# A change to a kernel

A Trainium2 kernel in Tile for eight cores. Each change is traced through the code before it is run; then its result is given, and at the end why.

## The inputs

From the reference program:

~~~python
D_MODEL = 1024
BATCH = 1
SEQ = 512
DEPTH = 2
N_MIXERS = 2
N_CONV = (DEPTH + 1) // 2
N_ATTN = DEPTH // 2
CONV_WIDTH = 31
N_HEADS = 16
HEAD_DIM = D_MODEL // N_HEADS
BLOCK_Q = 128
PEER_HEADS = 8
PEER_DQ = 256
PEER_DQH = PEER_DQ // 2
N_KEYS = 128
N_EXPERTS = N_KEYS * N_KEYS
PEER_TOPK = 16
PEER_CHUNK = 128
ADA_CHUNKS = 6
EPS = 1e-6
kernel_name = 'hybrid_conv_stickbreak_peer_adaln'
_drawn_inputs = setup_float32
def setup_float32(seed: int = 0) -> dict:
    key = jax.random.key(0)
    ks = jax.random.split(key, 24)
    D = D_MODEL
    n = jax.random.normal
    f = jnp.float32
    inv = D ** -0.5
    return {
        'x': n(ks[0], (BATCH, SEQ, D), f),
        'c': n(ks[1], (BATCH, D), f),
        'ada_w': n(ks[2], (DEPTH, D, ADA_CHUNKS * D), f) * (0.5 * inv),
        'ada_b': n(ks[3], (DEPTH, ADA_CHUNKS * D), f) * 0.01,
        'norm_mix_g': 1.0 + 0.02 * n(ks[4], (DEPTH, D), f),
        'norm_ffn_g': 1.0 + 0.02 * n(ks[5], (DEPTH, D), f),
        'cv_w_in': n(ks[6], (N_CONV, D, 2 * D), f) * inv,
        'cv_b_in': n(ks[7], (N_CONV, 2 * D), f) * 0.01,
        'cv_w_dw': n(ks[8], (N_CONV, CONV_WIDTH, D), f) * CONV_WIDTH ** -0.5,
        'cv_b_dw': n(ks[9], (N_CONV, D), f) * 0.01,
        'cv_ln_g': 1.0 + 0.02 * n(ks[10], (N_CONV, D), f),
        'cv_ln_b': n(ks[11], (N_CONV, D), f) * 0.01,
        'cv_w_out': n(ks[12], (N_CONV, D, D), f) * inv,
        'cv_b_out': n(ks[13], (N_CONV, D), f) * 0.01,
        'sb_w_qkv': n(ks[14], (N_ATTN, D, 3 * N_HEADS * HEAD_DIM), f) * inv,
        'sb_w_o': n(ks[15], (N_ATTN, N_HEADS * HEAD_DIM, D), f) * (N_HEADS * HEAD_DIM) ** -0.5,
        'pk_w_q': n(ks[16], (DEPTH, D, PEER_HEADS * PEER_DQ), f) * inv,
        'pk_keys': n(ks[17], (DEPTH, PEER_HEADS, 2, N_KEYS, PEER_DQH), f) * PEER_DQH ** -0.5,
        'pk_u': n(ks[18], (DEPTH, N_EXPERTS, D), f) * inv,
        'pk_v': n(ks[19], (DEPTH, N_EXPERTS, D), f),
        'final_g': 1.0 + 0.02 * n(ks[20], (D,), f),
    }
def setup_float32(seed=0):
    import zlib
    import numpy as np
    out = dict(_drawn_inputs(seed))
    spreads = {}
    factors = {'norm_mix_g': 2.736,
     'cv_b_in': 4.221,
     'cv_b_dw': 3.205,
     'cv_ln_g': 2.922,
     'cv_ln_b': 4.126,
     'cv_b_out': 3.014,
     'final_g': 2.939}
    for name, (base, spread) in spreads.items():
        noise = np.random.default_rng([zlib.crc32(name.encode()), seed]).standard_normal(out[name].shape)
        drawn = base * np.exp(spread * noise) if base else spread * noise
        out[name] = __import__('jax').numpy.asarray(drawn.astype(out[name].dtype))
    for name, factor in factors.items():
        out[name] = (out[name] * factor).astype(out[name].dtype)
    return out
def setup_inputs():
    return {k: jnp.asarray(v).astype(jnp.bfloat16) for k, v in setup_float32(0).items()}
~~~

## The kernel

This version passes the check below.

~~~python
from concourse import mybir
import concourse.bass as bass
BF = mybir.dt.bfloat16
F16 = mybir.dt.float16
F32 = mybir.dt.float32
I32 = mybir.dt.int32
ALU = mybir.AluOpType
ACTF = mybir.ActivationFunctionType
AX = mybir.AxisListType
ET = mybir.EngineType
S8 = ("core_a", "core_b", "hbm")
GROUPS = [list(range(8))]
EPS = 1e-6
NEG = -3.0e38
SYNC = mybir.DependencyInfo(mybir.DependencyClass.Sync, mybir.DependencyReason.DATA)
def input_shard_spec():
    return {
        "c": (None, S8),
        "ada_w": (None, S8, None),
        "cv_w_dw": (None, None, S8),
        "cv_b_dw": (None, S8),
        "pk_w_q": (None, None, S8),
        "pk_keys": (None, S8, None, None, None),
        "pk_u": (None, S8, None),
        "pk_v": (None, S8, None),
    }
def kernel(tc, ins, outs):
    nc = tc.nc
    out = outs[0]
    V, A, P, T, SP = nc.vector, nc.scalar, nc.gpsimd, nc.tensor, nc.sync
    pid = SP.partition_id()
    with (
        tc.sbuf_pool(name="c", bufs=1) as cp,
        tc.sbuf_pool(name="big", bufs=1) as big,
        tc.psum_pool(name="psum", bufs=8) as pp,
    ):
        def psum(dt=F32, n=None):
            return pp.tile([128, n or (512 if dt == F32 else 1024)], dt, name="ps", tag="ps")
        def exchange(dst, src, **kw):
            with tc.collective(replica_groups=GROUPS, shared_outs=[dst], sems=1) as cc:
                inc = cc.remote_dma_broadcast_einops(dst, src, remote_sem=cc.sems[0], **kw)
                cc.wait_inc(cc.sems[0], inc, acquire=[dst], expected_ns=2500)
        def bc(ap, shape, axis):
            return ap.unsqueeze(axis).to_broadcast(shape)
        flight = []
        def load(out_, in_, depth=2):
            i = SP.dma_start(out=out_, in_=in_)
            if len(flight) >= depth:
                tc.add_manual_dep(i.ins, flight[-depth].ins.name, SYNC, reason="bound the loads in flight")
            flight.append(i)
            return i
        vg = cp.tile([32, 128], BF, name="vg")
        vr = cp.tile([34, 128], BF, name="vr")
        vw = cp.tile([32, 128], BF, name="vw")
        cT = cp.tile([128, 1], BF, name="cT")
        def rows(ap):
            return ap.rearrange("(r q) -> r q", q=128)
        A.dma_start(out=cT[:], in_=ins["c"][0, :].rearrange("(p o) -> p o", o=1))
        A.dma_start(out=vw[0:31, :], in_=ins["cv_w_dw"][0])
        A.dma_start(out=vw[31:32, :], in_=ins["cv_b_dw"][0:1, :])
        csig = cp.tile([128, 1], F32, name="csig")
        adab = cp.tile([96, 128], BF, name="adab")
        with tc.manual_schedule(engines={ET.Activation}):
            A.activation(csig[:], cT[:], ACTF.Sigmoid)
            A.dma_start(out=adab[:], in_=ins["ada_b"].rearrange("l (r q) -> (l r) q", q=128))
            A.dma_start(out=vg[0:16, :], in_=ins["norm_mix_g"].rearrange("l (r q) -> (l r) q", q=128))
            A.dma_start(out=vg[16:32, :], in_=ins["norm_ffn_g"].rearrange("l (r q) -> (l r) q", q=128))
        ada = [big.tile([128, 6144], BF, name=f"ada{l}", offset=81920 + 12288 * l) for l in range(2)]
        def load_ada(l, *parts):
            for i in parts:
                load(ada[l][:, 1024 * i:1024 * i + 1024], ins["ada_w"][l, :, 1024 * i:1024 * i + 1024], depth=3)
        xt = [cp.tile([128, 2, 1024], BF, name=f"xt{h}", tag="ob", bufs=2) for h in range(2)]
        win = big.tile([128, 8, 256], BF, name="win", offset=24576)
        xs = [big.tile([32, 1024], BF, name=f"xs{h}", offset=28672 + 2048 * h) for h in range(2)]
        for h in range(2):
            for i in range(2):
                load(xt[h][:, i, :], ins["x"][0, 256 * h + 128 * i:256 * h + 128 * i + 128, :], depth=3)
            if h == 0:
                load_ada(0, 0, 1)
                SP.dma_start(out=vr[32:34, :], in_=ins["cv_b_in"][0].rearrange("(g q) -> g q", q=1024)[:, bass.ds(pid * 128, 128)])
                for g in (1, 0):
                    for k in (0, 4):
                        load(win[:, k:k + 4, 128 * g:128 * g + 128], ins["cv_w_in"][0, 128 * k:128 * k + 512, bass.ds(pid * 128 + 1024 * g, 128)].rearrange("(k p) f -> p k f", p=128), depth=3)
                for (r0, v) in ((0, ins["cv_ln_g"][0, :]), (8, ins["cv_ln_b"][0, :]), (16, ins["cv_b_out"][0, :]), (24, ins["final_g"][:])):
                    SP.dma_start(out=vr[r0:r0 + 8, :], in_=rows(v))
        load_ada(0, 2, 3, 4, 5)
        wo, wq, kn, nat, vt, UT = {}, {}, {}, {}, {}, {}
        RA, RB = 0, 32768
        def load_wo(m, src):
            wo[m] = big.tile([128, 8, 1024], BF, name=f"wo{m}", offset=65536)
            for k in range(8):
                load(wo[m][:, k, :], src[128 * k:128 * k + 128, :], depth=2 if m else 3)
        def load_routing(l):
            wq[l] = cp.tile([128, 8, 256], BF, name="wq")
            for k in (0, 4):
                load(wq[l][:, k:k + 4, :], ins["pk_w_q"][l, 128 * k:128 * k + 512, :].rearrange("(k p) f -> p k f", p=128))
            kn[l] = cp.tile([128, 2, 128], BF, name="kn")
            load(kn[l][:], ins["pk_keys"][l, 0].rearrange("c n d -> n c d"))
        def load_u(l, *tiles):
            for a in tiles:
                nat[l, a] = big.tile([128, 1024], BF, name=f"nat{l}{a}", offset=(RA if l else RB) + 2048 * a)
                load(nat[l, a][:], ins["pk_u"][l, 128 * a:128 * a + 128, :], depth=2 if l else 3)
        def load_v(l):
            for a in range(16):
                vt[l, a] = big.tile([128, 1024], BF, name=f"vt{l}{a}", offset=(RA if l else RB) + 2048 * a)
                load(vt[l, a][:], ins["pk_v"][l, 128 * a:128 * a + 128, :])
        for h in range(2):
            load(xs[h][:], ins["x"][0, bass.ds(pid * 32 + 256 * h, 32), :], depth=3)
        load_u(0, 0)
        load_wo(0, ins["cv_w_out"][0])
        load_u(0, 1, 2, 3, 4)
        load_routing(0)
        load_u(0, *range(5, 16))
        load_ada(1, *range(6))
        onesf = cp.tile([128, 128], F32, name="onesf")
        P.memset(onesf[:], 1.0)
        id16 = cp.tile([128, 128], F16, name="id16")
        P.affine_select(out=id16[:], in_=onesf[:], pattern=[[-1, 128]], compare_op=ALU.is_equal, fill=0.0, base=0, channel_multiplier=1)
        idb = cp.tile([128, 128], BF, name="idb")
        V.tensor_copy(idb[:], id16[:])
        mean16 = cp.tile([128, 128], F16, name="mean16")
        V.memset(mean16[:], 1.0 / 1024.0)
        meanb = cp.tile([128, 128], BF, name="meanb")
        V.memset(meanb[:], 1.0 / 1024.0)
        u = cp.tile([128, 544], F16, name="u")
        V.memset(u[:, 0:32], 0.0)
        ca = cp.tile([128, 1], F16, name="ca")
        va = cp.tile([128, 128], F32, name="va")
        vc = cp.tile([128, 34], F32, name="vc")
        vwc = cp.tile([128, 32], F32, name="vwc")
        gmix = [va[:, 8 * l:8 * l + 8] for l in range(2)]
        gffn = [va[:, 16 + 8 * l:24 + 8 * l] for l in range(2)]
        lng, lnb, bout, fing = vc[:, 0:8], vc[:, 8:16], vc[:, 16:24], vc[:, 24:32]
        bin0, bin1, wdw, bdw = vc[:, 32:33], vc[:, 33:34], vwc[:, 0:31], vwc[:, 31:32]
        SH = [128, 8, 32]
        def flat(ap):
            return ap.rearrange("p a b -> p (a b)")
        def rsqrt(y, v, n):
            t = cp.tile([128, n], F32, name=f"nt{n}", tag=f"nt{n}", bufs=2)
            w = cp.tile([128, n], F32, name=f"nw{n}", tag=f"nw{n}", bufs=2)
            V.tensor_scalar(out=y.bitcast(I32), in0=v.bitcast(I32), scalar1=-0.5, scalar2=1597463007.0, op0=ALU.mult, op1=ALU.add)
            V.tensor_tensor(out=t[:], in0=y, in1=y, op=ALU.mult)
            V.tensor_scalar(out=y, in0=y, scalar1=0.37480021, scalar2=None, op0=ALU.mult)
            V.tensor_tensor(out=t[:], in0=t[:], in1=v, op=ALU.mult)
            V.scalar_tensor_tensor(out=w[:], in0=t[:], scalar=-3.337006270686025, in1=t[:], op0=ALU.add, op1=ALU.mult)
            V.scalar_tensor_tensor(out=y, in0=w[:], scalar=5.005098142192727, in1=y, op0=ALU.add, op1=ALU.mult)
        M = [None, None]
        msums = {}
        def mod_sums(l, j0, j1, i0=None, i1=None):
            i0, i1 = (j0, j1) if i0 is None else (i0, i1)
            pm = psum()
            if (l, j0) not in msums:
                msums[l, j0] = cp.tile([128, 8 * (j1 - j0)], F32, name=f"ms{l}{j0}")
            for b in range(8 * i0, 8 * i1):
                T.matmul(pm[:, b:b + 1], ada[l][:, 128 * b:128 * b + 128], ca[:], start=b == 8 * i0, stop=True, skip_group_check=True)
            (V.tensor_copy if j0 else A.copy)(msums[l, j0][:, 8 * (i0 - j0):8 * (i1 - j0)], pm[:, 8 * i0:8 * i1])
        def mod_send(l, j0, j1):
            mg = cp.tile([128, 8, 8 * (j1 - j0)], F32, name=f"mg{l}{j0}", tag="mg")
            exchange(mg[:], msums[l, j0][:], repeat="R p j -> S p R j")
            msums[l, j0] = mg
        def mod_use(l, j0, j1):
            mg = msums[l, j0]
            if j0 == 0:
                M[l] = cp.tile([128, 6, 8], F32, name=f"m{l}")
            m = M[l][:, j0:j1, :]
            V.tensor_reduce(out=flat(m), in_=mg[:].rearrange("p r j -> p j r"), axis=AX.X, op=ALU.add)
            V.tensor_tensor(out=flat(m), in0=flat(m), in1=va[:, 32 + 48 * l + 8 * j0:32 + 48 * l + 8 * j1], op=ALU.add)
            for (j, g) in ((1, gmix[l]), (4, gffn[l])):
                if j0 <= j < j1:
                    V.scalar_tensor_tensor(out=M[l][:, j, :], in0=M[l][:, j, :], scalar=1.0, in1=g, op0=ALU.add, op1=ALU.mult)
        def mod(l, name):
            return M[l][:, ("b1", "a1", "g1", "b2", "a2", "g2").index(name), :]
        kT = {}
        def transpose_keys(l):
            kT[l] = cp.tile([128, 2, 128], BF, name="kT")
            ps = psum(BF)
            for c in range(2):
                T.transpose(ps[:, 128 * c:128 * c + 128], kn[l][:, c, :], idb[:])
            V.tensor_copy(flat(kT[l][:]), ps[:, 0:256])
        def transpose_u(l, *tiles):
            for a in tiles:
                UT[l, a] = big.tile([128, 1024], BF, name=f"UT{l}{a}", offset=(RB if l else RA) + 2048 * a)
                ps = psum(BF)
                for c in range(8):
                    T.transpose(ps[:, 128 * c:128 * c + 128], nat[l, a][:, 128 * c:128 * c + 128], idb[:])
                eng = V.tensor_copy if a in ((0, 1, 3, 4, 9, 11, 13, 15) if l else (2, 5, 8)) else A.copy
                eng(UT[l, a][:], ps[:])
        def rstd_of(h, sqb):
            pv = psum()
            for k in range(8):
                T.matmul(pv[:, 0:32], meanb[:], sqb[:, k, :], start=k == 0, stop=k == 7)
            ve = cp.tile([128, 32], F32, name=f"ve{h}")
            V.tensor_scalar(out=ve[:], in0=pv[:, 0:32], scalar1=EPS, scalar2=None, op0=ALU.add)
            rs = cp.tile([128, 32], F32, name=f"rs{h}")
            rsqrt(rs[:], ve[:], 32)
            return rs
        xres = [cp.tile(SH, F32, name=f"xres{h}") for h in range(2)]
        sqx = [cp.tile(SH, BF, name=f"sqx{h}") for h in range(2)]
        xa = [cp.tile(SH, F32, name=f"xa{h}") for h in range(2)]
        hall = [None, None]
        def residual(h, pz, g, j0, j1, square=None):
            n = j1 - j0
            d = cp.tile([128, 8, 32], F32, name=f"dres{h}")
            V.tensor_tensor(out=d[:, j0:j1, :], in0=pz[:, 0:32 * n].rearrange("p (a b) -> p a b", b=32), in1=bc(g[:, j0:j1], [128, n, 32], 2), op=ALU.mult)
            V.tensor_tensor(out=xres[h][:, j0:j1, :], in0=xres[h][:, j0:j1, :], in1=d[:, j0:j1, :], op=ALU.add)
            if square is A:
                A.activation(flat(sqx[h][:, j0:j1, :]), flat(xres[h][:, j0:j1, :]), ACTF.Square)
            else:
                V.tensor_tensor(out=sqx[h][:, j0:j1, :], in0=xres[h][:, j0:j1, :], in1=xres[h][:, j0:j1, :], op=ALU.mult)
        def project_residual(h, src, w, g1, square=None):
            pj = psum()
            for j in range(8):
                for k in range(8):
                    T.matmul(pj[:, 32 * j:32 * j + 32], w[:, k, 128 * j:128 * j + 128], src[:, k, :], start=k == 0, stop=k == 7)
            residual(h, pj, g1, 0, 8, square)
        def normed_gather(h, a, b, mid=None):
            V.tensor_tensor(out=xa[h][:], in0=xres[h][:], in1=bc(a, SH, 2), op=ALU.mult)
            if mid:
                mid()
            r = rstd_of(h, sqx[h])
            V.tensor_tensor(out=xa[h][:], in0=xa[h][:], in1=bc(r[:], SH, 1), op=ALU.mult)
            hm = cp.tile(SH, F16, name=f"hm{h}")
            V.tensor_tensor(out=hm[:], in0=xa[h][:], in1=bc(b, SH, 2), op=ALU.add)
            t = cp.tile([128, 8, 256], F16, name=f"hall{h}")
            exchange(t[:], flat(hm[:]), repeat="R p f -> S p R f")
            v = t[:].rearrange("p r (c t) -> p r c t", t=32)
            hall[h] = lambda c: v[:, :, c, :]
        ssq = cp.tile([128, 4], F32, name="ssq")
        rst = cp.tile([128, 4], F32, name="rst")
        xn = [cp.tile([128, 2, 1024], F16, name=f"xn{h}", tag="oa", bufs=2) for h in range(2)]
        xT = [big.tile([128, 8, 256], F16, name=f"xT{h}", offset=16384 + 4096 * h) for h in range(2)]
        diag = big.tile([128, 31, 128], BF, name="diag", offset=106496)
        gb = cp.tile([128, 8], F32, name="gb")
        def conv_norm(h):
            junk = [cp.tile([128, 1024], F16, name="junk", tag="gs", bufs=2) for _ in range(2)]
            s = ssq[:, 2 * h:2 * h + 2]
            A.activation(junk[0][:], xt[h][:, 0, :], ACTF.Square, accum_out=s[:, 0:1])
            V.tensor_tensor_reduce(out=junk[1][:], in0=xt[h][:, 1, :], in1=xt[h][:, 1, :], scale=1.0, scalar=0.0, op0=ALU.mult, op1=ALU.add, accum_out=s[:, 1:2])
        def conv_rstd(h):
            s = ssq[:, 2 * h:2 * h + 2]
            V.tensor_scalar(out=s, in0=s, scalar1=1.0 / 1024.0, scalar2=EPS, op0=ALU.mult, op1=ALU.add)
            r = rst[:, 2 * h:2 * h + 2]
            rsqrt(r, s, 2)
        def conv_scale(h):
            r = rst[:, 2 * h:2 * h + 2]
            for i in range(2):
                V.tensor_scalar(out=xn[h][:, i, :], in0=xt[h][:, i, :], scalar1=r[:, i:i + 1], scalar2=None, op0=ALU.mult)
        xp = {}
        def conv_transpose(h):
            for (c0, c1) in ((0, 4), (4, 7), (7, 8)):
                ps = psum(F16)
                xp[h, c0] = ps
                for c in range(c0, c1):
                    for i in range(2):
                        T.transpose(ps[:, 256 * (c - c0) + 128 * i:256 * (c - c0) + 128 * i + 128], xn[h][:, i, 128 * c:128 * c + 128], id16[:])
        def conv_modulate(h):
            for (c0, c1) in ((4, 7), (0, 4), (7, 8)):
                for c in range(c0, c1):
                    a1, b1 = mod(0, "a1"), mod(0, "b1")
                    pslice = xp[h, c0][:, 256 * (c - c0):256 * (c - c0) + 256]
                    if c0 == 4:
                        A.activation(xT[h][:, c, :], pslice, ACTF.Identity, bias=b1[:, c:c + 1], scale=a1[:, c:c + 1])
                    else:
                        V.tensor_scalar(out=xT[h][:, c, :], in0=pslice, scalar1=a1[:, c:c + 1], scalar2=b1[:, c:c + 1], op0=ALU.mult, op1=ALU.add)
        def conv_in(h, mid=None):
            pga = psum()
            for g in (1, 0):
                if g == 0 and mid:
                    mid()
                for n1, k in enumerate((0, 4, 1, 5, 2, 3, 6, 7)):
                    T.matmul(pga[:, 256 * g:256 * g + 256], win[:, k, 128 * g:128 * g + 128], xT[h][:, k, :], start=n1 == 0, stop=n1 == 7)
            sg = cp.tile([128, 256], F32, name=f"dres{h}")
            A.activation(sg[:], pga[:, 256:512], ACTF.Sigmoid, bias=bin1)
            V.scalar_tensor_tensor(out=u[:, 32 + 256 * h:288 + 256 * h], in0=pga[:, 0:256], scalar=bin0, in1=sg[:], op0=ALU.add, op1=ALU.mult)
        cvr = {}
        dw = {}
        def conv_dw(h, k0=0, k1=31):
            if k0 == 0:
                dw[h] = psum()
            pc = dw[h]
            for k in range(k0, k1):
                T.matmul(pc[:, 0:256], diag[:, k, :], u[:, 256 * h + 2 + k:256 * h + 258 + k], start=k == 0, stop=k == 30)
            if k1 < 31:
                return
            cvs = cp.tile([128, 256], F16, name=f"cvs{h}")
            A.activation(cvs[:], pc[:, 0:256], ACTF.Identity, bias=bdw)
            cvr[h] = cp.tile(SH, F16, name=f"cvr{h}")
            exchange(cvr[h][:], cvs[:].rearrange("p (s t) -> p s t", t=32), rearrange="R p S f -> S p R f")
        xsT = {}
        def conv_residual_in(h):
            ps = psum(BF)
            xsT[h] = ps
            for k in range(8):
                T.transpose(ps[:, 32 * k:32 * k + 32], xs[h][:, 128 * k:128 * k + 128], idb[0:32, 0:32])
        def conv_residual_add(h):
            ps = xsT[h]
            V.tensor_tensor(out=xres[h][:], in0=ps[:, 0:256].rearrange("p (a b) -> p a b", b=32), in1=bc(gb[:], SH, 2), op=ALU.add)
        xc, yh = {}, {}
        def conv_ln_mean(h):
            pmu = psum()
            for k in range(8):
                T.matmul(pmu[:, 0:32], mean16[:], cvr[h][:, k, :], start=k == 0, stop=k == 7)
            xc[h] = xa[h]
            V.tensor_tensor(out=xc[h][:], in0=cvr[h][:], in1=bc(pmu[:, 0:32], SH, 1), op=ALU.subtract)
            A.activation(flat(sqx[h][:]), flat(xc[h][:]), ACTF.Square)
            V.tensor_tensor(out=xc[h][:], in0=xc[h][:], in1=bc(lng, SH, 2), op=ALU.mult)
        def conv_ln_norm(h):
            rs = rstd_of(h, sqx[h])
            V.tensor_tensor(out=xc[h][:], in0=xc[h][:], in1=bc(rs[:], SH, 1), op=ALU.mult)
        def conv_ln_act(h):
            V.tensor_tensor(out=xc[h][:], in0=xc[h][:], in1=bc(lnb, SH, 2), op=ALU.add)
            ysg = cp.tile(SH, F32, name=f"dres{h}")
            A.activation(flat(ysg[:]), flat(xc[h][:]), ACTF.Sigmoid)
            yh[h] = cp.tile(SH, F16, name=f"hm{h}")
            V.tensor_tensor(out=yh[h][:], in0=xc[h][:], in1=ysg[:], op=ALU.mult)
        iota7 = cp.tile([128, 128], I32, name="iota7")
        code = cp.tile([128, 2, 69], I32, name="code")
        iotan = cp.tile([128, 128, 16], F16, name="iotan")
        nones = cp.tile([128, 128], F16, name="nones")
        ntri = cp.tile([128, 128], F16, name="ntri")
        cmask = cp.tile([128, 128], F16, name="cmask")
        nmask = cp.tile([128, 128], F16, name="nmask")
        def late_constants():
            P.iota(iota7[:], pattern=[[1, 128]], base=0, channel_multiplier=0)
            P.iota(code[:, :, 0:32], pattern=[[0, 2], [16, 2], [1, 16]], base=0, channel_multiplier=0)
            P.iota(code[:, :, 32:47], pattern=[[0, 2], [16, 3], [1, 5]], base=32, channel_multiplier=0)
            P.iota(code[:, :, 47:69], pattern=[[0, 2], [16, 11], [1, 2]], base=80, channel_multiplier=0)
            for g in range(4):
                P.iota(iotan[:, 32 * g:32 * g + 32, :], pattern=[[1, 32], [0, 16]], base=32 * g, channel_multiplier=0, allow_small_or_imprecise_dtypes=True)
            P.memset(nones[:], -1.0)
            P.affine_select(out=ntri[:], in_=nones[:], pattern=[[-1, 128]], compare_op=ALU.is_ge, fill=0.0, base=0, channel_multiplier=1)
            P.affine_select(out=cmask[:], in_=onesf[:], pattern=[[1, 128]], compare_op=ALU.is_gt, fill=0.0, base=0, channel_multiplier=-1)
            P.tensor_scalar(out=nmask[:], in0=cmask[:], scalar1=1.0, scalar2=60000.0, op0=ALU.subtract, op1=ALU.mult)
        sk, tops, best, rt, RT, onehot, act, gr, yr = {}, {}, {}, {}, {}, {}, {}, {}, {}
        def scores(l, h, fill):
            pq = psum()
            for c in range(2):
                for k in range(8):
                    T.matmul(pq[:, 256 * c:256 * c + 256], wq[l][:, k, 128 * c:128 * c + 128], hall[h](k), start=k == 0, stop=k == 7)
            qT = cp.tile([128, 2, 256], F16, name=f"qT{h}")
            A.copy(flat(qT[:]), pq[:])
            fill()
            sk[h] = cp.tile([128, 4, 128], F32, name=f"sk{h}")
            pss = psum()
            for i in range(2):
                for c in range(2):
                    T.matmul(pss[:, 256 * i + 128 * c:256 * i + 128 * c + 128], qT[:, c, 128 * i:128 * i + 128], kT[l][:, c, :], start=True, stop=True)
            V.scalar_tensor_tensor(
                out=sk[h][:].bitcast(I32), in0=pss[:].rearrange("p (a b) -> p a b", b=128).bitcast(I32), scalar=-128,
                in1=bc(iota7[:], [128, 4, 128], 1), op0=ALU.bitwise_and, op1=ALU.bitwise_or)
        def choose(l, h):
            tops = cp.tile([128, 2, 2, 16], F32, name=f"tops{h}")
            tv = tops[:].rearrange("p i c k -> p (i c) k")
            for i in range(4):
                V.max(tv[:, i, 0:8], sk[h][:, i, :])
            for i in range(4):
                V.match_replace(out=sk[h][:, i, :], in_to_replace=tv[:, i, 0:8], in_values=sk[h][:, i, :], imm_value=NEG)
            for i in range(4):
                V.max(tv[:, i, 8:16], sk[h][:, i, :])
            cand = cp.tile([128, 2, 69], F32, name=f"cand{h}")
            for (i0, ni, nj, s0) in ((0, 2, 16, 0), (2, 3, 5, 32), (5, 11, 2, 47)):
                shp = [128, 2, ni, nj]
                V.tensor_tensor(
                    out=cand[:, :, s0:s0 + ni * nj].rearrange("p h (i j) -> p h i j", j=nj),
                    in0=bc(tops[:, :, 0, i0:i0 + ni], shp, 3), in1=bc(tops[:, :, 1, 0:nj], shp, 2), op=ALU.add)
            V.scalar_tensor_tensor(out=cand[:].bitcast(I32), in0=cand[:].bitcast(I32), scalar=-256, in1=code[:], op0=ALU.bitwise_and, op1=ALU.bitwise_or)
            best = cp.tile([128, 2, 16], F32, name=f"best{h}")
            ti = cp.tile([128, 2, 2, 16], I32, name=f"ti{h}")
            tif = cp.tile([128, 2, 2, 16], F16, name=f"tif{h}")
            for i in range(2):
                V.max(best[:, i, 0:8], cand[:, i, :])
            V.tensor_scalar(out=ti[:], in0=tops[:].bitcast(I32), scalar1=127, scalar2=None, op0=ALU.bitwise_and)
            for i in range(2):
                V.match_replace(out=cand[:, i, :], in_to_replace=best[:, i, 0:8], in_values=cand[:, i, :], imm_value=NEG)
            V.tensor_copy(tif[:], ti[:])
            for i in range(2):
                V.max(best[:, i, 8:16], cand[:, i, :])
            rt[h] = cp.tile([128, 3, 32], F16, name=f"rt{h}")
            df = cp.tile([128, 2, 16], F32, name=f"df{h}")
            V.tensor_tensor(out=df[:], in0=best[:], in1=best[:, :, 0:1].to_broadcast([128, 2, 16]), op=ALU.subtract)
            ex = cp.tile([128, 2, 16], F32, name=f"ex{h}")
            A.activation(flat(ex[:]), flat(df[:]), ACTF.Exp)
            rk = cp.tile([128, 2, 32], I32, name=f"rk{h}")
            bi = flat(best[:]).bitcast(I32)
            V.tensor_scalar(out=rk[:, 0, :], in0=bi, scalar1=4, scalar2=15, op0=ALU.logical_shift_right, op1=ALU.bitwise_and)
            V.tensor_scalar(out=rk[:, 1, :], in0=bi, scalar1=15, scalar2=None, op0=ALU.bitwise_and)
            rkf = cp.tile([128, 2, 32], F16, name=f"rkf{h}")
            V.tensor_copy(rkf[:], rk[:])
            shp = [128, 2, 16, 16]
            ohr = [cp.tile(shp, F16, name=f"ohr{c}") for c in range(2)]
            for c in range(2):
                V.tensor_tensor(out=ohr[c][:], in0=bc(rkf[:, c, :].rearrange("p (h k) -> p h k", k=16), shp, 2), in1=bc(iotan[:, 0:16, :], shp, 1), op=ALU.is_equal)
            for c in range(2):
                V.tensor_tensor(out=ohr[c][:], in0=ohr[c][:], in1=bc(tif[:, :, c, :], shp, 3), op=ALU.mult)
            zs = cp.tile([128, 2], F32, name=f"zs{h}")
            V.tensor_reduce(out=zs[:], in_=ex[:], axis=AX.X, op=ALU.add)
            for c in range(2):
                with nc.allow_low_precision(reason="sum of one nonzero integer below 128"):
                    V.tensor_reduce(out=rt[h][:, 1 + c, :].rearrange("p (h k) -> p h k", k=16), in_=ohr[c][:].rearrange("p h r k -> p h k r"), axis=AX.X, op=ALU.add)
            rz = cp.tile([128, 2], F32, name=f"rz{h}")
            V.reciprocal(rz[:], zs[:])
            V.tensor_tensor(out=rt[h][:, 0, :].rearrange("p (a b) -> p a b", b=16), in0=ex[:], in1=bc(rz[:], [128, 2, 16], 2), op=ALU.mult)
        def send_choices(l, h):
            pr = psum(F16)
            for v in range(3):
                for i in range(2):
                    T.transpose(pr[0:16, 0:768].rearrange("p (s v t) -> p s v t", v=3, t=32)[:, 4 * i:4 * i + 4, v, :], rt[h][:, v, 16 * i:16 * i + 16], id16[:])
            rs16 = cp.tile([16, 8, 96], F16, name="rs16")
            V.tensor_copy(flat(rs16[:]), pr[0:16, 0:768])
            RT[h] = cp.tile([128, 96], F16, name=f"RT{h}")
            exchange(RT[h][:], rs16[:], rearrange="R k S f -> S (R k) f")
        def onehots(l, h):
            gate, i1v, i2v = RT[h][:, 0:32], RT[h][:, 32:64], RT[h][:, 64:96]
            i1i = cp.tile([128, 2, 32], I32, name="i1i")
            ob = [cp.tile([128, 128, 16], F16, name="ob", tag="ob", bufs=2) for _ in range(2)]
            shp = [128, 128, 16]
            V.tensor_copy(i1i[:, 0, :], i1v)
            V.tensor_tensor(out=ob[0][:], in0=iotan[:], in1=bc(i2v[:, 0:16], shp, 1), op=ALU.is_equal)
            V.tensor_scalar(out=i1i[:, 1, :], in0=i1i[:, 0, :], scalar1=7, scalar2=None, op0=ALU.bitwise_and)
            V.tensor_scalar(out=i1i[:, 0, :], in0=i1i[:, 0, :], scalar1=3, scalar2=None, op0=ALU.logical_shift_right)
            i1f = cp.tile([128, 2, 32], F16, name="i1f")
            V.tensor_copy(i1f[:], i1i[:])
            ohi = cp.tile([128, 16, 32], F16, name="ohi")
            olo = cp.tile([128, 8, 32], F16, name="olo")
            for (t, n, c) in ((ohi, 16, 0), (olo, 8, 1)):
                s4 = [128, n, 2, 16]
                V.tensor_tensor(out=t[:].rearrange("p n (q t) -> p n q t", t=16), in0=bc(iotan[:, 0:n, :], s4, 2), in1=bc(i1f[:, c, :].rearrange("p (q t) -> p q t", t=16), s4, 1), op=ALU.is_equal)
            V.tensor_tensor(out=olo[:], in0=olo[:], in1=bc(gate, [128, 8, 32], 1), op=ALU.mult)
            for p in range(2):
                if p:
                    V.tensor_tensor(out=ob[p][:], in0=iotan[:], in1=bc(i2v[:, 16:32], shp, 1), op=ALU.is_equal)
                oa = cp.tile(shp, F16, name="oa", tag="oa", bufs=2)
                s4 = [128, 16, 8, 16]
                V.tensor_tensor(
                    out=oa[:].rearrange("p (h l) t -> p h l t", l=8),
                    in0=bc(ohi[:, :, 16 * p:16 * p + 16], s4, 2), in1=bc(olo[:, :, 16 * p:16 * p + 16], s4, 1), op=ALU.mult)
                onehot[h, p] = (ob[p], oa)
        def gates(l, h, p):
            ob, oa = onehot[h, p]
            gs = cp.tile([128, 8, 16, 16], F16, name="gs", tag="gs", bufs=2)
            gsv = gs[:].rearrange("p r i t -> p (r i) t")
            for q4 in range(4):
                pgm = psum()
                for tt in range(4):
                    t = 4 * q4 + tt
                    T.matmul(pgm[:, 128 * tt:128 * tt + 128], ob[:, :, t], oa[:, :, t], start=True, stop=True)
                A.copy(gsv[:, :, 4 * q4:4 * q4 + 4], pgm[:].rearrange("p (t i) -> p i t", i=128))
            if p == 0:
                gr[h] = big.tile([128, 2, 8, 16, 16], F16, name=f"gr{l}{h}", offset=98304 + 8192 * h)
            exchange(gr[h][:, p].rearrange("p r i t -> p r (i t)"), gs[:].rearrange("p r i t -> p r (i t)"), rearrange="R p S f -> S p R f")
        def expert_in(l, h, p):
            if p == 0:
                act[h] = big.tile([128, 16, 256], F16, name=f"act{l}{h}", offset=81920 + 8192 * h)
            pu = psum()
            for b in range(2):
                for c in range(8):
                    T.matmul(pu[:, 256 * b:256 * b + 256], UT[l, 2 * p + b][:, 128 * c:128 * c + 128], hall[h](c), start=c == 0, stop=c == 7)
            A.activation(flat(act[h][:, 2 * p:2 * p + 2, :]), pu[:], ACTF.Gelu)
        def weigh(l, h):
            for a in range(0, 16, 2):
                for b in range(2):
                    av = act[h][:, a + b, :].rearrange("p (s q t) -> p s q t", q=2, t=16)
                    V.tensor_tensor(out=av, in0=av, in1=gr[h][:, :, :, a + b, :].rearrange("p q s t -> p s q t"), op=ALU.mult)
        def expert_out(l, h, j, n, last):
            yp = yr[h, "out"] if (h, "out") in yr else None
            if yp is None:
                yp = cp.tile([128, 8, 4, 32], F16, name="yp", tag=f"yp{h}")
                yr[h, "out"], yr[h, "j0"] = yp, j
            j0 = yr[h, "j0"]
            pv = psum()
            for b in range(n):
                for a in range(16):
                    T.matmul(pv[:, 256 * b:256 * b + 256], vt[l, a][:, 128 * (j + b):128 * (j + b) + 128], act[h][:, a, :], start=a == 0, stop=a == 15)
            eng = A.copy if j in ((0, 2, 6) if h == 0 else (2, 3, 6, 7)) else V.tensor_copy
            eng(yp[:, :, j - j0:j - j0 + n, :].rearrange("p s j t -> p j s t"), pv[:, 0:256 * n].rearrange("p (j s t) -> p j s t", s=8, t=32))
            if last:
                m = j + n - j0
                t = cp.tile([128, 8, 32 * m], F16, name=f"yr{h}", tag=f"yr{h}", bufs=2)
                exchange(t[:], yp[:, :, 0:m, :].rearrange("p s j t -> p s (j t)"), rearrange="R p S f -> S p R f")
                yr[h, "in", j0] = (t, m)
                del yr[h, "out"]
        def reduce_out(l, h, j0):
            t, m = yr[h, "in", j0]
            pz = psum()
            for r in range(8):
                T.matmul(pz[:, 0:32 * m], id16[:], t[:, r, :], start=r == 0, stop=r == 7)
            residual(h, pz, mod(l, "g2"), j0, j0 + m)
        qk, vv, zt, spt, et = {}, {}, {}, {}, {}
        wqkv = cp.tile([128, 8, 384], BF, name="wqkv")
        attn_off = [98304]
        def attn_tile(cols, name):
            t = big.tile([128, cols], F16, name=name, offset=attn_off[0])
            attn_off[0] += 2 * cols
            return t
        def attn_qkv(h):
            pq = psum()
            for s in range(2):
                for k in range(8):
                    T.matmul(pq[:, 256 * s:256 * s + 256], wqkv[:, k, 128 * s:128 * s + 128], hall[h](k), start=k == 0, stop=k == 7)
            qk[h] = attn_tile(512, f"qk{h}")
            A.mul(qk[h][:, 0:256], pq[:, 0:256], 0.125)
            V.tensor_copy(qk[h][:, 256:512], pq[:, 256:512])
            pv = psum()
            for k in range(8):
                T.matmul(pv[:, 0:256], wqkv[:, k, 256:384], hall[h](k), start=k == 0, stop=k == 7)
            vT = cp.tile([128, 256], F16, name="vT")
            A.copy(vT[:], pv[:, 0:256])
            pt = psum(F16)
            for i in range(2):
                T.transpose(pt[:, 128 * i:128 * i + 128], vT[:, 128 * i:128 * i + 128], id16[:])
            vv[h] = attn_tile(256, f"vv{h}")
            V.tensor_copy(vv[h][:], pt[:, 0:256])
        def blocks(h):
            own = [(2 * h, 0, 256, 0), (2 * h + 1, 256, 128, 128)]
            return [own] if h == 0 else [[(0, 0, 256, 0), (1, 256, 256, 0)], own]
        def attn_scores(h, hd):
            lo = 64 * hd
            for b, bl in enumerate(blocks(h)):
                z = psum()
                zt[h, hd, b] = z
                w = bl[-1][1] + bl[-1][2]
                for (s, c0, n, t0) in bl:
                    T.matmul(z[:, c0:c0 + n], qk[s // 2][lo:lo + 64, 256 + 128 * (s % 2):384 + 128 * (s % 2)], qk[h][lo:lo + 64, t0:t0 + n], start=c0 == 0, stop=True, skip_group_check=True)
                sp = attn_tile(w, f"sp{h}{hd}{b}")
                spt[h, hd, b] = sp
                A.activation(sp[:], z[:, 0:w], ACTF.Softplus)
                if w == 384:
                    dg = sp[:].rearrange("p (a b) -> p a b", b=128)[:, 0:3:2, :]
                    V.tensor_tensor(out=dg, in0=dg, in1=bc(cmask[:], [128, 2, 128], 1), op=ALU.mult)
        def attn_sums(h, hd):
            flatb = [(b, x) for b, bl in enumerate(blocks(h)) for x in bl]
            for n1, (b, (s, c0, n, t0)) in enumerate(flatb):
                z = zt[h, hd, b]
                own = s >= 2 * h
                if own:
                    T.matmul(z[:, c0:c0 + 128], id16[:], nmask[:], start=False, stop=False, skip_group_check=True)
                for (b2, (s2, c2, n2, t2)) in flatb[n1:]:
                    T.matmul(z[:, c0 + t2 - t0:c0 + n], (ntri if s2 == s else nones)[:], spt[h, hd, b2][:, c2:c2 + n2], start=False, stop=s2 == 2 * h + 1, skip_group_check=True)
            for b, bl in enumerate(blocks(h)):
                w = bl[-1][1] + bl[-1][2]
                e = attn_tile(w, f"e{h}{hd}{b}")
                et[h, hd, b] = e
                A.activation(e[:], zt[h, hd, b][:, 0:w], ACTF.Exp)
        orr = {}
        def attn_values(h):
            oT = cp.tile([128, 256], F16, name=f"cvs{h}")
            for hd in range(2):
                lo = 64 * hd
                po = psum()
                flatb = [(b, x) for b, bl in enumerate(blocks(h)) for x in bl]
                for n1, (b, (s, c0, n, t0)) in enumerate(flatb):
                    T.matmul(po[lo:lo + 64, t0:256], vv[s // 2][:, 128 * (s % 2) + lo:128 * (s % 2) + lo + 64], et[h, hd, b][:, c0:c0 + n], start=n1 == 0, stop=n1 == len(flatb) - 1, skip_group_check=True)
                V.tensor_copy(oT[lo:lo + 64, :], po[lo:lo + 64, 0:256])
            orr[h] = cp.tile(SH, F16, name=f"cvr{h}")
            exchange(orr[h][:], oT[:].rearrange("p (s t) -> p s t", t=32), rearrange="R p S f -> S p R f")
        rfin = {}
        def output_rstd(h):
            V.tensor_tensor(out=xa[h][:], in0=xres[h][:], in1=bc(fing, SH, 2), op=ALU.mult)
            rfin[h] = rstd_of(h, sqx[h])
        def output(h):
            r = rfin[h]
            fo = cp.tile(SH, BF, name=f"hm{h}")
            V.tensor_tensor(out=fo[:], in0=xa[h][:], in1=bc(r[:], SH, 1), op=ALU.mult)
            pf = psum(BF)
            for k in range(8):
                T.transpose(pf[0:32, 128 * k:128 * k + 128], fo[:, k, :], idb[:])
            os_ = cp.tile([32, 1024], BF, name=f"os{h}", tag="gs", bufs=2)
            V.tensor_copy(os_[:], pf[0:32, :])
            oall = big.tile([32, 8, 1024], BF, name=f"oall{h}", offset=32768 if h else 65536)
            exchange(oall[:], os_[:], repeat="R p f -> S p R f")
            SP.dma_start(out=out[0, 256 * h:256 * h + 256, :].rearrange("(r p) d -> p r d", p=32), in_=oall[:])
        def warm(n):
            ps = psum()
            for _ in range(n):
                T.matmul(ps[:, 0:128], mean16[:], mean16[:], start=True, stop=True)
        with tc.manual_schedule(engines={ET.PE}):
            with tc.manual_schedule(engines={ET.Activation, ET.DVE, ET.Pool}):
                V.tensor_tensor(out=ca[:], in0=csig[:], in1=cT[:], op=ALU.mult)
                ps = psum(BF)
                T.transpose(ps[:, 0:32], vw[:], idb[0:32, 0:32])
                V.tensor_copy(vwc[:], ps[:, 0:32])
                conv_norm(0)
                mod_sums(0, 0, 2)
                mod_send(0, 0, 2)
                ps = psum(BF)
                T.transpose(ps[:, 0:32], vg[:], idb[0:32, 0:32])
                T.transpose(ps[:, 32:128], adab[:], idb[0:96, 0:96])
                A.copy(va[:], ps[:, 0:128])
                warm(12)
                conv_rstd(0)
                conv_scale(0)
                conv_transpose(0)
                for k in range(15, 31, 4):
                    P.tensor_tensor(out=diag[:, k:k + 4, :], in0=bc(idb[:], [128, 4, 128], 1), in1=bc(wdw[:, k:k + 4], [128, 4, 128], 2), op=ALU.mult)
                ps = psum(BF)
                T.transpose(ps[:, 0:34], vr[:], idb[0:34, 0:34])
                warm(8)
                mod_use(0, 0, 2)
                conv_modulate(0)
                V.tensor_copy(vc[:], ps[:, 0:34])
                for k in range(15):
                    V.tensor_scalar(out=diag[:, k, :], in0=idb[:], scalar1=wdw[:, k:k + 1], scalar2=None, op0=ALU.mult)
                conv_in(0)
                conv_norm(1)
                conv_rstd(1)
                conv_scale(1)
                conv_dw(0)
                late_constants()
                conv_transpose(1)
                conv_modulate(1)
                mod_sums(0, 2, 6)
                mod_send(0, 2, 6)
                conv_residual_in(0)
                conv_ln_mean(0)
                conv_in(1, lambda: conv_ln_norm(0))
                transpose_u(0, 0)
                conv_ln_act(0)
                conv_dw(1, 0, 10)
                mod_use(0, 2, 6)
                V.tensor_tensor(out=gb[:], in0=bout, in1=mod(0, "g1"), op=ALU.mult)
                conv_residual_add(0)
                project_residual(0, yh[0], wo[0], mod(0, "g1"), A)
                normed_gather(0, mod(0, "a2"), mod(0, "b2"), lambda: conv_dw(1, 10, 21))
                conv_dw(1, 21, 31)
            conv_residual_in(1)
            conv_residual_add(1)
            transpose_keys(0)
            transpose_u(0, 1, 2, 3, 4, 5, 6)
            def peer_start(l, hooks):
                scores(l, 0, lambda: expert_in(l, 0, 0))
                if 3 not in hooks or l:
                    choose(l, 0)
                for p in range(6):
                    if p:
                        expert_in(l, 0, p)
                    if p in hooks:
                        hooks[p]()
            def peer_front(l):
                expert_in(l, 0, 6)
                if l == 0:
                    mod_sums(1, 0, 6, 2, 4)
                send_choices(l, 0)
                onehots(l, 0)
                expert_in(l, 0, 7)
                if l == 0:
                    mod_sums(1, 0, 6, 4, 6)
                scores(l, 1, lambda: expert_in(l, 1, 0))
                choose(l, 1)
                if l == 0:
                    mod_send(1, 0, 6)
                    mod_use(1, 0, 6)
                expert_in(l, 1, 1)
                gates(l, 0, 0)
                expert_in(l, 1, 2)
                gates(l, 0, 1)
                expert_in(l, 1, 3)
                expert_in(l, 1, 4)
                send_choices(l, 1)
                weigh(l, 0)
                onehots(l, 1)
                for p in range(5, 8):
                    expert_in(l, 1, p)
            def peer_out_a(l):
                expert_out(l, 0, 0, 2, False)
                gates(l, 1, 0)
                expert_out(l, 0, 2, 2, True)
                gates(l, 1, 1)
                expert_out(l, 0, 4, 2, False)
                weigh(l, 1)
                expert_out(l, 0, 6, 2, True)
            def hook0():
                conv_ln_mean(1)
                transpose_u(0, 7)
            def hook1():
                conv_ln_norm(1)
                conv_ln_act(1)
                transpose_u(0, 8, 9)
            def hook2():
                project_residual(1, yh[1], wo[0], mod(0, "g1"))
                transpose_u(0, 10, 11)
            def hook3():
                normed_gather(1, mod(0, "a2"), mod(0, "b2"))
                choose(0, 0)
                transpose_u(0, 12, 13)
            with tc.manual_schedule(engines={ET.DVE}):
                peer_start(0, {0: hook0, 1: hook1, 2: hook2, 3: hook3, 4: lambda: transpose_u(0, 14, 15), 5: lambda: mod_sums(1, 0, 6, 0, 2)})
            load_v(0)
            for k in range(3):
                load(wqkv[:, :, 128 * k:128 * k + 128], ins["sb_w_qkv"][0, :, bass.ds(pid * 128 + 1024 * k, 128)].rearrange("(k p) f -> p k f", p=128))
            load_wo(1, ins["sb_w_o"][0])
            with tc.manual_schedule(engines={ET.DVE}):
                peer_front(0)
            load_routing(1)
            load_u(1, *range(16))
            peer_out_a(0)
            expert_out(0, 1, 0, 2, False)
            reduce_out(0, 0, 0)
            reduce_out(0, 0, 4)
            expert_out(0, 1, 2, 1, False)
            normed_gather(0, mod(1, "a1"), mod(1, "b1"))
            expert_out(0, 1, 3, 1, True)
            expert_out(0, 1, 4, 2, False)
            attn_qkv(0)
            attn_scores(0, 0)
            attn_scores(0, 1)
            expert_out(0, 1, 6, 2, True)
            attn_sums(0, 0)
            attn_sums(0, 1)
            reduce_out(0, 1, 0)
            transpose_keys(1)
            transpose_u(1, 0)
            attn_values(0)
            transpose_u(1, 1, 2)
            reduce_out(0, 1, 4)
            transpose_u(1, 3, 4)
            normed_gather(1, mod(1, "a1"), mod(1, "b1"))
            transpose_u(1, 5)
            project_residual(0, orr[0], wo[1], mod(1, "g1"))
            transpose_u(1, 6, 7, 8)
            normed_gather(0, mod(1, "a2"), mod(1, "b2"))
            transpose_u(1, 9, 10, 11, 12)
            attn_qkv(1)
            attn_scores(1, 0)
            attn_scores(1, 1)
            transpose_u(1, 13, 14, 15)
            load_v(1)
            def finish_attention():
                project_residual(1, orr[1], wo[1], mod(1, "g1"))
            def both_sums():
                attn_sums(1, 0)
                attn_sums(1, 1)
            peer_start(1, {0: both_sums, 2: lambda: attn_values(1), 4: finish_attention})
            normed_gather(1, mod(1, "a2"), mod(1, "b2"))
            with tc.manual_schedule(engines={ET.DVE}):
                peer_front(1)
            peer_out_a(1)
            expert_out(1, 1, 0, 2, True)
            reduce_out(1, 0, 0)
            expert_out(1, 1, 2, 2, True)
            reduce_out(1, 0, 4)
            expert_out(1, 1, 4, 1, False)
            output_rstd(0)
            expert_out(1, 1, 5, 1, True)
            output(0)
            reduce_out(1, 1, 0)
            expert_out(1, 1, 6, 2, True)
            reduce_out(1, 1, 2)
            reduce_out(1, 1, 4)
            reduce_out(1, 1, 6)
            output_rstd(1)
            output(1)
~~~

## The check

Each version is built for the chip and then run in the instruction-level simulator with its race detector on. The run must end, and the outputs must be finite and agree with the reference within bounds. A version can fail by a data race, a semaphore race, a deadlock, NaN or inf, wrong values, a read of memory that it has not written, or a refusal by the build. The simulator fills memory that was never written with NaN and refuses most reads of bytes that still belong to an earlier tile. Tile gives a tile its slot at its first write; tiles of one tag take their slots in the order in which the code first writes them, while other ready work may be reordered; a deadlock over slots is found when the kernel is built.

## Change 1, to the kernel above

~~~diff
--- before.py
+++ after.py
@@ -40,6 +40,10 @@
             with tc.collective(replica_groups=GROUPS, shared_outs=[dst], sems=1) as cc:
                 inc = cc.remote_dma_broadcast_einops(dst, src, remote_sem=cc.sems[0], **kw)
                 cc.wait_inc(cc.sems[0], inc, acquire=[dst], expected_ns=2500)
+        def reduce_exchange(dst, src, pattern):
+            with tc.collective(replica_groups=GROUPS, shared_ins=[src], shared_outs=[dst], sems=1) as cc:
+                inc = cc.remote_dma_broadcast_einops(dst, src, remote_sem=cc.sems[0], reduce=pattern, op=ALU.add)
+                cc.wait_inc(cc.sems[0], inc, acquire=[dst], acquire_for_writing=[src], expected_ns=2500)
         def bc(ap, shape, axis):
             return ap.unsqueeze(axis).to_broadcast(shape)
         flight = []
@@ -475,16 +479,13 @@
             eng(yp[:, :, j - j0:j - j0 + n, :].rearrange("p s j t -> p j s t"), pv[:, 0:256 * n].rearrange("p (j s t) -> p j s t", s=8, t=32))
             if last:
                 m = j + n - j0
-                t = cp.tile([128, 8, 32 * m], F16, name=f"yr{h}", tag=f"yr{h}", bufs=2)
-                exchange(t[:], yp[:, :, 0:m, :].rearrange("p s j t -> p s (j t)"), rearrange="R p S f -> S p R f")
+                t = cp.tile([128, 32 * m], F16, name=f"yr{h}", tag=f"yr{h}", bufs=2)
+                reduce_exchange(t[:], yp[:, :, 0:m, :].rearrange("p s j t -> p s (j t)"), "R p S f -> S p f")
                 yr[h, "in", j0] = (t, m)
                 del yr[h, "out"]
         def reduce_out(l, h, j0):
             t, m = yr[h, "in", j0]
-            pz = psum()
-            for r in range(8):
-                T.matmul(pz[:, 0:32 * m], id16[:], t[:, r, :], start=r == 0, stop=r == 7)
-            residual(h, pz, mod(l, "g2"), j0, j0 + m)
+            residual(h, t, mod(l, "g2"), j0, j0 + m)
         qk, vv, zt, spt, et = {}, {}, {}, {}, {}
         wqkv = cp.tile([128, 8, 384], BF, name="wqkv")
         attn_off = [98304]
~~~

### Trace

1. The diff, hunk by hunk.
 - Hunk 1 adds `reduce_exchange(dst, src, pattern)`: a collective over the same eight cores with `shared_ins=[src]`, `shared_outs=[dst]`, one semaphore, `reduce=pattern, op=ALU.add`. Its wait acquires `dst` and also `acquire_for_writing=[src]`.
 - Hunk 2a, in `expert_out`: `t` shrinks from [128, 8, 32*m] to [128, 32*m] F16, under tag `yr{h}`, bufs=2.
 - Hunk 2b: the send of `yp` uses pattern "R p S f -> S p f" in place of "R p S f -> S p R f".
 - Hunk 2c, in `reduce_out`: one PSUM tile and eight identity matmuls are removed, and `residual` gets `t` in place of `pz`.

2. Shapes. `yp` is [128, 8, 4, 32] F16. For m=4 the source view is [128, 8, 128], and for m=2 it is `yp[:, :, 0:2, :]`, giving [128, 8, 64] with a slot step of 128 elements. The j and t dims merge because 32 elements of t are contiguous under j's step of 32. With S=8 taken out and R summed, each core gets [128, 32*m], which is `t`'s shape: 128 columns for m=4, 64 for m=2. Partition p stays dim 0 on both sides, so no later dim steps partitions. The shapes agree.

3. Value of the sum. Before, core S received `t[p, r, f]`, equal to core r's `yp[p, S, f]`, and `T.matmul(pz[:, 0:32 * m], id16[:], t[:, r, :], ...)` summed r=0..7. Now the removed axis R is summed by the transfer. First trip r=0, middle r=4 and last r=7 all enter under `ALU.add`. Core S takes slice S, the same 32 tokens as before, so no index moves.

4. Does the narrower accumulation break the bounds? The old sum was fp32 in PSUM over F16 inputs. The result now lands in F16, and intermediates may be F16 as well. Eight terms round at about 5e-4 relative each, and the inputs already had that rounding. The sum is multiplied by g2 and added to the fp32 `xres`, and the output is BF, which is coarser. Expert outputs are sums of 128 gated rows, far below 65504. The values stay close.

5. `residual` reads `pz[:, 0:32 * n].rearrange("p (a b) -> p a b", b=32)`. With `t` of 32*m columns and n=m, the slice is the whole tile. The operation is V.tensor_tensor with F16 SBUF in0, F32 SBUF in1 and F32 out. All three start at partition 0, so both SBUF inputs share a quadrant, and a DVE input may be any dtype. It is legal. `d` and `xres` are unchanged.

6. Who orders a peer's read of `yp`? The old form pushed a core's own `yp`, whereas a reducing transfer may read `yp` on all eight cores. Could a peer read it before the copies into it end? `shared_ins=[src]` declares the source as touched by peers, so the collective's entry covers both the readiness of `src` and that of `dst`. The last copy, for instance `expert_out(0, 0, 2, 2, True)`, is traced before the collective in program order, so it is a tracked write of that tile.

7. Could the next group overwrite `yp` while a peer still reads? Tag `yp0` has bufs=1 by default. In layer 0, the copies for j=4 need the slot after the j0=0 exchange. The wait names `acquire_for_writing=[src]`, which is the edge needed, and the new tile's first write follows the release of the old one, the wait being one of its accessors. One semaphore carries both meanings, with count `inc` from the call itself. Whether that count covers all readers lies inside the helper, which the printed lines do not show; no line contradicts it.

8. Accumulate hazard. The Trainium skill's DMA page says another write landing between an accumulate's read and its write is lost, so eight cores adding independently into one `t` would lose addends. It would also add onto unwritten bytes, since no line zeroes `t`. The call gives a reduce pattern with R gone from the output and declares `src` as shared input, which fits one reducer per destination combining eight sources. The same page describes the inline unit as an elementwise reduce of streams. Which form is built is not in the printed lines, so the danger stays open but unproven.

9. Slots of `yr1` in layer 1. Four exchanges occur: j0=0 (m=2), 2 (m=2), 4 (m=2, from `4,1` and `5,1`) and 6 (m=2). The third is traced before `reduce_out(1, 1, 0)` with bufs=2, so it needs the first tile released. That reader was on PE and is now DVE's tensor_tensor. At this point only `engines={ET.PE}` is scheduled manually, so DVE work may go ahead. The reader needs only tile one's arrival, `g2` and `xres[1]`, none of which depends on the third exchange. `yp1` is likewise released once exchange two ends. There is no cycle. For `yr0` only two tiles exist per layer; layer 1's first waits on layer 0's `reduce_out(0, 0, 0)`, which is traced long before.

10. PE and PSUM neighbours. Removing eight matmuls and a bank only relaxes the "ps" tag. `rstd_of` still follows through `sqx`. The removed wait of PE on `t` becomes DVE's tracked wait on `t` through `acquire=[dst]`. Space falls: `t` goes from 2048 to 256 bytes per slot.

11. Dtype rules of the build. The reduce is F16 to F16 with no cast. A low-precision guard like the one around `V.tensor_reduce` could fire on an F16 add; no printed line places one on this call.

12. Weighing. Values, shapes, slots and operands close. The riskiest new access is a peer's read of `yp` against its next writer; `shared_ins=[src]` with `acquire_for_writing=[src]` closes it. What remains is the helper's own handling of eight addends and its dtype check. The forecast is that the version passes, with a build refusal the next likeliest and wrong values after it.

Verdict before the run: it passes the check (chance of passing: 66 in 100).

### Result

The version passed the check.

## Why change 1 passed

A near version failed with a data race:

~~~text
concourse.bass_interp.WorkerRaceCondition: Worker process crashed during simulation: 1 (exit code 1), 2 (exit code 1), 3 (exit code 1), 4 (exit code 1), 5 (exit code 1), 6 (exit code 1), 7 (exit code 1), 8 (exit code 1)
Worker 1 raised bass_rust.RaceCondition: Multi-core race on yp_1928: prior op issued by core 1, current op issued by core 0 (detected on core 0)
WRITE(yp_1928) without proper synchronization with prior op READ(yp_1795) that updates collective_4_88 to 24, but this WRITE only waited on collective_4_88 >= 16.
[cut]
~~~

From that version to this one:

~~~diff
--- before.py
+++ after.py
@@ -44,5 +44,5 @@
             with tc.collective(replica_groups=GROUPS, shared_ins=[src], shared_outs=[dst], sems=1) as cc:
                 inc = cc.remote_dma_broadcast_einops(dst, src, remote_sem=cc.sems[0], reduce=pattern, op=ALU.add)
-                cc.wait_inc(cc.sems[0], inc, acquire=[dst], expected_ns=2500)
+                cc.wait_inc(cc.sems[0], inc, acquire=[dst], acquire_for_writing=[src], expected_ns=2500)
         def bc(ap, shape, axis):
             return ap.unsqueeze(axis).to_broadcast(shape)
~~~

The easiest place to break is the reuse of `yp`. `yp = cp.tile([128, 8, 4, 32], F16, name="yp", tag=f"yp{h}")` takes one slot per half, because `cp` has `bufs=1`. The next group's copies therefore overwrite the bytes just offered to the peers.

The rule, from the settled facts: with `reduce=` each receiver pulls its slice from all eight cores' sources. `remote_sem` counts the peers' reads of this core's source, 64 in all. `cc.wait_inc` holds later accesses to the buffers in `acquire=`, and later writes of those in `acquire_for_writing=`. A core's own sum in `t` can be ready while slower peers still read its `yp`, and `acquire=[dst]` does not name `yp`, so it does not protect `yp`. `acquire_for_writing=[src]` makes the next write of that slot wait for the count.

The near version lacks only this argument. Its message names the pair: core 1's READ(yp_1795) raises `collective_4_88` to 24, while core 0's WRITE(yp_1928) waited only for 16. The message does not say which tag or group it was, or where the 16 came from.

The sum is sound: R goes from the pattern, `t` is [128, 32*m], and `residual` reads exactly 32*n columns with n equal to m. No accumulation into unwritten `t` is involved, since receivers pull. The chip was not run.

The trace in hindsight. Step 7 decided it: the single `yp` slot, its next write, and `acquire_for_writing=[src]`. One statement there is false: "One semaphore carries both meanings". The count is of the peers' reads of this core's source, 64, and not of arrivals in `dst`. Step 10 says that the wait on `t` comes "through `acquire=[dst]`": that argument holds the read of `t` for the peers' reads of this core's source, and its count is not one of the arrival of the sum. Step 9's "needs only tile one's arrival" leaves out the same wait; it is on the first group's count and makes no cycle with the third exchange.

Step 7 left open whether the count covers all readers; the rule above answers that, and the near version's message agrees in that a peer's read raises the semaphore. Step 8's doubt about eight adders on one `t` closes by the pull rule. The F16 and builder-check doubts of steps 4 and 11 close for this check by the pass. Step 6 guessed what `shared_ins` covers; the result only agrees with it. The recounts hold: 2048 to 256 bytes per slot, four `yr1` exchanges in layer 1, two `yr0` tiles per layer.

To carry over. When a pushed exchange becomes a broadcast with `reduce=`, peers read the local source, so check that the source's next writer, here the next tile in a one-slot tag, waits for the peers' read count through `acquire_for_writing`.
